# A change to a kernel

A Trainium2 kernel in raw Bass. Each change is traced through the code before it is run; then its result is given, and at the end why.

## The inputs

From the reference program:

~~~python
D_MODEL = 1024
BATCH = 1
SEQ = 1024
DEPTH = 2
DEC_BATCH = 8
DEC_SEQ = 4
PAST_LEN = 1024
PAGE_SIZE = 128
N_META = 16
N_A_LAYERS = (DEPTH + 1) // 2
N_C_LAYERS = DEPTH // 2
W_A = D_MODEL // 2
H_A = 8
DH_A = W_A // H_A
Q_BLOCK = 128
SB_BIAS_INIT = -6.0
W_B = D_MODEL // 2
POOL_WINDOWS = (2, 4, 8, 16)
POOL_GROUPS = len(POOL_WINDOWS)
POOL_GC = W_B // POOL_GROUPS
POOL_MAX = max(POOL_WINDOWS)
INNER_C = 2 * D_MODEL
H_C = 4
DH_C = INNER_C // H_C
CONV_W = 4
CHUNK = 128
EPS = 1e-6
F32 = jnp.float32
kernel_name = 'hybrid_stickbreak_pool_mlstm_decoder_step'
~~~

The reference program's inputs, by name, type and shape:

~~~text
x_prompt: float32 [1, 1024, 1024]
x_sample: float32 [8, 4, 1024]
cache_sb_k: float32 [1, 80, 128, 8, 64]
cache_sb_v: float32 [1, 80, 128, 8, 64]
page_table: int32 [8, 8]
state_pool: float32 [1, 8, 15, 512]
state_C: float32 [1, 8, 4, 512, 512]
state_n: float32 [1, 8, 4, 512]
state_m: float32 [1, 8, 4]
state_conv: float32 [1, 8, 3, 2048]
meta_tokens: float32 [16, 1024]
norm_g: float32 [2, 1024]
final_norm_g: float32 [1024]
w_in_a: float32 [1, 1024, 3072]
w_out_a: float32 [1, 1024, 1024]
sb_bias: float32 [1, 8]
w_pool: float32 [1, 4, 128, 128]
pool_scale: float32 [1, 512]
w_in_c: float32 [1, 1024, 4104]
b_gate_c: float32 [1, 8]
conv_w: float32 [1, 4, 2048]
conv_b: float32 [1, 2048]
w_q: float32 [1, 4, 512, 512]
w_k: float32 [1, 4, 512, 512]
w_v: float32 [1, 4, 512, 512]
skip_c: float32 [1, 2048]
outnorm_g: float32 [1, 2048]
w_out_c: float32 [1, 2048, 1024]
~~~

## The kernel

This version passes the check below. Parts that the changes do not touch are left out, as marked.

~~~python
from contextlib import ExitStack
import concourse.bass as bass
import numpy as np
from concourse import mybir
F32 = mybir.dt.float32
F32R = mybir.dt.float32r
I32 = mybir.dt.int32
BF16 = mybir.dt.bfloat16
ALU = mybir.AluOpType
ACT = mybir.ActivationFunctionType
P = 128
D = 1024
KD = D // P
META = 16
SEQ = 1024
B = 8
TS = 4
NS = B * TS
PROMPT = META + SEQ
R8 = 64
S0 = 32
T = PROMPT + R8
# ... lines 23 to 25 left out
WA = 512
HA = 8
DA = 64
PAIRS = HA // 2
PAST = 1024
PAGES = PAST // P
PW = (2, 4, 8, 16)
PRE = 15
# ... lines 34 to 37 left out
INNER = HC * DH
CW = 4
CP = CW - 1
KI = INNER // P
SQ = NS + META
XT = SQ + SEQ
XCH = ((0, 358), (358, 716), (716, XT))
GW = XT + NT + B + XT
NEG = -1e30
BANK = 512
# ... lines 48 to 79 left out
def tok(ap, i):
    return ap[:, META + P * i:META + P * (i + 1)] if i < NT else ap[:, PROMPT:T]
# ... lines 82 to 93 left out
class Space:
    def __init__(self, nc, ctx, stage):
        self.nc, self.ctx, self.stage, self.sems, self.place = nc, ctx, stage, [], {}
# ... lines 97 to 101 left out
    def sb(self, name, shape, dt=F32):
        self.place[name] = -(-self.nc.sbuf_base // 32) * 32
# ... lines 104 to 107 left out
    def over(self, old, name, shape, dt, skip=0):
        return self.nc.alloc_sbuf_tensor_at(f"{self.stage}_{name}", shape, dt, offset=self.place[old] + skip)
    def ps(self, name, shape):
        return self.ctx.enter_context(self.nc.psum_tensor(f"{self.stage}_{name}", shape, F32))
    def sem(self, name):
        self.sems.append(self.nc.alloc_semaphore(name=f"{self.stage}_{name}"))
        return self.sems[-1]
SBUF_TOP = 229344
XS = 4
KS = 4
WR = 3
# ... lines 119 to 137 left out
def even_input(nc, d, const, half, wcol, bias, biasN, table, x_bufs, work, vcol, prefT, xh, xl, mixT, qT, kT, v, kt, qS, kS, last_rows, pool_bufs, w, w_in, kt_out, v_out):
    u, win, wp, un, edge = pool_bufs
    with ExitStack() as ctx:
# ... lines 141 to 147 left out
        ps = s.ps("ps", [P, 8, BANK])
        const_in, landed, turned, constants_saved, g_in, edge_zero = (
            s.sem(n) for n in ("const_in", "landed", "turned", "constants_saved", "g_in", "edge_zero"))
        x_in = [s.sem(f"x_in{m}") for m in range(NT + 1)]
# ... lines 152 to 160 left out
        def x_rows(m):
# ... lines 162 to 190 left out
        def _(sp):
# ... lines 192 to 241 left out
            sp.dma_start(prompt[META:PROMPT].rearrange("(i p) c -> p i c", p=P), v[:, 0:NT, :]).then_inc(v_out, 16)
            sp.dma_start(prompt[0:META, :], v[0:META, NT, :]).then_inc(v_out, 16)
# ... lines 244 to 246 left out
        def _(pe):
# ... lines 248 to 299 left out
            def mix_window(n, g):
# ... lines 301 to 309 left out
                pe.matmul(rest[:, SC - 736:T - 736], wp[:, g, :], sample_u(ww), start=True, stop=True).then_inc(full, 1)
# ... lines 311 to 327 left out
            def values(h):
                for i in range(NT + 1):
# ... lines 330 to 332 left out
                    for k in range(KD):
                        if i == 0 and k % VK == 0:
                            pe.wait_ge(wl_done, NF + 1 + VP * h + k // VK + 1)
                        high, low = tok(xh[:, k, :], i), tok(xl[:, k, :], i)
# ... lines 337 to 370 left out
        def _(act):
            def high(t):
                act.wait_ge(w_in[t % WR], 16 * (t // WR + 1))
# ... lines 374 to 376 left out
            def high_pieces(tiles, count, freed):
                for t in tiles:
                    act.wait_ge(w_in[t % WR], 16 * (t // WR + 1))
# ... lines 380 to 406 left out
            def squares(m):
                rows = x_rows(m)
                act.wait_ge(x_in[m], 32 if x_order[m] == NT else 16)
# ... lines 410 to 414 left out
            def high_x(m):
                i = x_order[m]
                act.wait_ge(xt_full, m + 1)
                for b in range(2):
                    k = slice(4 * b, 4 * b + 4)
                    if i < NT:
                        act.activation(xh[:, k, META + P * i:META + P * (i + 1)], x_bank(m, b), ACT.Copy).then_inc(xh_done, 1)
                    else:
                        act.activation(xh[:, k, 0:META], x_bank(m, b)[:, :, 0:META], ACT.Copy)
                        act.activation(xh[:, k, PROMPT:T], x_bank(m, b)[:, :, 0:R8], ACT.Copy).then_inc(xh_done, 1)
            act.dma_start(g_row[:, :], d["norm_g"][0:1, :].to_broadcast([P, D])).then_inc(g_in, 16)
# ... lines 426 to 444 left out
        def _(dve):
            link = chain(dve, link_s)
            def low(t):
                dve.wait_ge(wh_done, t + 1)
                dve.tensor_tensor(wl[:, t % 2], w[:, t % WR], wh[:, t % 2].bitcast(F32), ALU.subtract).then_inc(wl_done, 1)
# ... lines 450 to 456 left out
            def windows(g):
# ... lines 458 to 470 left out
                dve.tensor_tensor(win[:, 0, PRE:2 * PRE], edge[:, :], uu[:, PRE:2 * PRE], ALU.subtract).then_inc(diff_done, 1)
# ... lines 472 to 499 left out
            def mean(m):
                rows, q = x_rows(m), m % 2
                dve.wait_ge(ss_ready, m + 1)
                dve.tensor_scalar(stat[0:rows, q, 1:2], stat[0:rows, q, 0:1], 1.0 / D, EPS, ALU.mult, ALU.add).then_inc(msq_ready, 1)
# ... lines 504 to 569 left out
def attention_steps(nc, d, const, half, biasB, biasN, biasR, biasR_in, mixT, qT, kT, v, kt_out, v_out, table, kp, k_in, vp, v_in0, v_early):
# ... lines 571 to 576 left out
    with ExitStack() as ctx:
# ... lines 578 to 581 left out
        ps = s.ps("ps", [P, 8, BANK])
        z_full, tail_done, sig_done, rest_done, a_done, t_full, t_done, o_full, o_done, one_set = (
            s.sem(n) for n in ("z_full", "tail_done", "sig_done", "rest_done", "a_done", "t_full", "t_done", "o_full", "o_done", "one_set"))
# ... lines 585 to 596 left out
        def _(sp):
# ... lines 598 to 601 left out
            for b in range(B // 2):
                for h in range(HA):
                    r = 32 * (h // 2) + 8 * b + TS * (h % 2)
                    sp.dma_start(biasR[r:r + TS, 0:1], d["sb_bias"][:, h:h + 1].to_broadcast([TS, 1])).then_inc(biasR_in, 16)
# ... lines 606 to 608 left out
            for p in range(PAIRS - 1):
                sp.wait_ge(z_full, 2 * (NT + 1) * (p + 1))
# ... lines 611 to 613 left out
        def _(pe):
            def scores(g):
                p, t = GROUPS[g]
                rows = R8 if t == 0 else P
                if g >= 1:
                    pe.wait_ge(sig_done, 2 * g)
# ... lines 620 to 629 left out
                for j in range(2):
# ... lines 631 to 635 left out
                    last.then_inc(z_full, 1)
# ... lines 637 to 649 left out
            def weigh(g):
# ... lines 651 to 658 left out
                for b in blocks:
                    for j in range(2):
                        last = pe.matmul(ps[DA * j:DA * (j + 1), output_bank(2 * g + j), 0:rows], v[:, b, P * p + DA * j:P * p + DA * (j + 1)], aT[:, j, b, 0:rows],
                                         start=(b == blocks[0]), stop=(b == NT))
                        if b == NT:
                            last.then_inc(o_full, 1)
# ... lines 665 to 673 left out
        def _(act):
            def tail(n):
                p, t, j = step(n)
                act.wait_ge(z_full, n + 1)
# ... lines 678 to 683 left out
            def sigmoids(n):
                p, t, j = step(n)
                rows, L, h = META if t == 0 else P, min(keys[t], 2 * BANK), 2 * p + j
                act.wait_ge(z_full, n + 1)
# ... lines 688 to 691 left out
                act.activation(neg[0:rows, n % PN, 0:L], z, ACT.Sigmoid, bias=biasN[0:rows, h:h + 1], scale=-1.0).then_inc(sig_done, 1)
            def copy_turned(n):
                p, t, j = step(n)
                rows = META if t == 0 else P
                if n >= 2:
                    act.wait_ge(o_full, n - 1)
# ... lines 698 to 718 left out
        def _(dve):
            dve.memset(aT[:, :, NT, :], 0.0).then_inc(one_set, 1)
            dve.memset(rest[:, :, :], 1.0).then_inc(one_set, 1)
            def weights(n):
                p, t, j = step(n)
                rows, L = META if t == 0 else P, keys[t]
                dve.wait_ge(sig_done, n + 1)
# ... lines 726 to 734 left out
            def output(n):
# ... lines 736 to 739 left out
                dve.wait_ge(o_full, n + 1)
# ... lines 741 to 751 left out
def load_pages(eng, table, cache, b, j0, n, dst, sem):
# ... lines 753 to 774 left out
        in_q = a >= q_at and b <= q_at + pair * done
        in_k = a >= k_at and b <= k_at + pair * done
        in_kt = a >= kt_at and b <= kt_at + 4 * 2 * (NT + 1) * P
        if not (in_q or in_k or in_kt):
            return False
    return True
# ... lines 781 to 787 stand in the diff
    units = [(BG * g + bb, f) for g in range(G) for f in (1, 0) for bb in range(BG)]
    assert KS == BG
    halves = [(g, f) for g in range(G) for f in (1, 0)]
    with ExitStack() as ctx:
# ... lines 792 to 810 stand in the diff
        @block.sync
        def _(sp):
            cache_k = d["cache_sb_k"].rearrange("l n p h c -> (l n) p (h c)")
# ... lines 814 to 822 stand in the diff
            cache_v = d["cache_sb_v"].rearrange("l n p h c -> (l n) p (h c)")
            load_first_pages(pool, table, cache_v, vp, SLOTS_FREE[-1], len(PAGE_LIST), (v_first, v_first))
            for n in range(0, PAGES, 2):
                if n:
                    pool.wait_ge(o_full, n)
                for bb in range(BG):
                    for j in PAGE_ORDER[n:n + 2]:
                        load_pages(pool, table, cache_v, BG + bb, j, 1, page_place(vp, 1, bb, j), v_last[n // HALF])
        @block.tensor
        def _(pe):
            def turn_page(u, pg):
                n = HALF * u + pg
                if pg == 0:
                    pe.wait_ge(k_in[u % KS], 16 * HALF * (u // KS + 1))
# ... lines 837 to 841 left out
            def scores(u):
# ... lines 843 to 848 left out
                if first and u >= 2 * BG:
                    pe.wait_ge(sig_done, u // BG - 1)
# ... lines 851 to 855 left out
                last.then_inc(z_full, 1)
# ... lines 857 to 870 left out
            def output(m):
# ... lines 872 to 878 left out
                if g == 0:
                    if f == 1:
                        pe.wait_ge(v_in, 16 * PAGES)
                        pe.wait_ge(v_early[0], 16 * HALF * (BG - 1))
                    else:
                        pe.wait_ge(v_early[1], 16 * (SLOTS_FREE[-1] - HALF * (BG - 1)))
# ... lines 885 to 887 left out
                for j in range(HALF * f, HALF * (f + 1)):
                    for bb in range(BG):
                        last = pe.matmul(ps[32 * bb:32 * (bb + 1), 7, :], aT[:, j, 32 * bb:32 * (bb + 1)], page_place(vp, g, bb, j)[:, 0, :], start=False, stop=(j == HALF - 1))
                    last.then_inc(o_full, 1)
# ... lines 892 to 900 left out
            for u in range(2 * B):
                for pg in range(HALF):
                    if u + 1 < 2 * B:
                        turn_page(u + 1, pg)
                scores(u)
                if u >= BG + 2 and u % BG == 2:
                    turn_weights(u // BG - 1)
                elif u >= BG + 2 and u % BG == 3:
# ... lines 909 to 917 stand in the diff
                n = HALF * u + pg
                act.wait_ge(kt_full, n + 1)
                if u >= 2 and pg == 1:
                    act.wait_ge(z_full, u - 1)
                act.activation(kT[:, u % 2, :, P * pg:P * (pg + 1)], ps[:, 4 + n % 2, :].rearrange("p (c r) -> p c r", r=P), ACT.Copy).then_inc(kt_odd, 1)
            def pages_of(m, dst):
                f = halves[m][1]
                return dst[:, BANK * f:BANK * (f + 1)], ps[:, f, :]
            def positive(m):
                act.wait_ge(z_full, BG * (m + 1))
# ... lines 928 to 933 left out
            def negative(m):
# ... lines 935 to 940 left out
                last.then_inc(sig_done, 1)
            def copy_weights(m):
                g, f = halves[m]
                if f == 1:
                    act.wait_ge(t_full, 3 * g + 1)
                    if g >= 1:
                        act.wait_ge(o_full, PAGES * (g - 1) + HALF)
                    act.activation(aN[S0:R8, :], ps[0:NS, 3, 0:P], ACT.Copy).then_inc(t_done, 1)
                elif g >= 1:
                    act.wait_ge(o_full, PAGES * g)
                act.wait_ge(t_full, 3 * g + 2 + m % 2)
                act.activation(aT[:, HALF * f:HALF * (f + 1), :], ps[:, 6, :].rearrange("p (j r) -> p j r", r=P), ACT.Copy).then_inc(t_done, 1)
            for u in range(2 * B):
                copy_key(u, 1)
                if u >= BG + 1 and u % BG == 1:
                    positive(u // BG - 1)
                copy_key(u, 3)
                if u >= BG + 1 and u % BG == 1:
# ... lines 959 to 967 stand in the diff
            dve.wait_ge(q_zero, 1)
            for c in range(PAIRS):
                for j in range(2):
                    z = qB[DA * j:DA * (j + 1), c, 0, TS * j:TS * j + 1]
                    dst = bass.AP(z.tensor, z.offset, [z.ap[0], [32 * BG, G], [32 + 8, BG], [1, TS]])
                    last = dve.tensor_copy(dst, qS[DA * j:DA * (j + 1), c, :].rearrange("p (g b t) -> p g b t", g=G, t=TS))
            last.then_inc(q_set, 1)
            dve.wait_ge(biasR_in, 16 * B // 2 * HA)
            dve.tensor_scalar(biasR[:, 1:2], biasR[:, 0:1], -1.0, None, ALU.mult).then_inc(bias_set, 1)
            link(dve.memset(rest[:, LK:LK + 1], 1.0))
            def copy_key(u, pg):
                n = HALF * u + pg
                dve.wait_ge(kt_full, n + 1)
                if u >= 2 and pg == 0:
                    dve.wait_ge(z_full, u - 1)
                dve.tensor_copy(kT[:, u % 2, :, P * pg:P * (pg + 1)], ps[:, 4 + n % 2, :].rearrange("p (c r) -> p c r", r=P)).then_inc(kt_even, 1)
            def new_scores(g):
                dve.wait_ge(z_full, 2 * BG * g + BG)
                if g >= 1:
                    dve.wait_ge(sig_done, 2 * g - 1)
                dve.tensor_tensor(zn[:, :], ps[:, 2, 0:NS], const[:, C_DEC + NS * g:C_DEC + NS * (g + 1)], ALU.add).then_inc(zn_set, 1)
            def products(m):
                c = span_of(m)
                start = 1.0 if m % 2 == 0 else rest[:, PAST // 2:PAST // 2 + 1]
                dve.wait_ge(sig_done, m + 1)
# ... lines 993 to 998 left out
            def save(g):
                dve.wait_ge(o_full, PAGES * (g + 1))
# ... lines 1001 to 1013 left out
            for u in range(2 * B):
# ... lines 1015 to 1019 left out
                    new_scores(m // 2)
                if m >= 0 and u % BG == 2:
                    products(m)
                copy_key(u, 2)
                if m >= 0 and u % BG == 2:
                    weights(m)
                if u == 3 * BG + 1:
# ... lines 1027 to 1035 stand in the diff
    "out_ks": (1, B, TS, HA, DA), "out_vs": (1, B, TS, HA, DA),
    "out_pool_p": (1, 1, PRE, WA), "out_pool_s": (1, B, PRE, WA),
    "out_C_p": (1, 1, HC, DH, DH), "out_C_s": (1, B, HC, DH, DH),
    "out_n_p": (1, 1, HC, DH), "out_n_s": (1, B, HC, DH),
    "out_m_p": (1, 1, HC), "out_m_s": (1, B, HC),
    "out_conv_p": (1, 1, CP, INNER), "out_conv_s": (1, B, CP, INNER),
# ... lines 1042 to 1052 left out
def load_gates(nc, sp, d, w, w_in):
    win = d["w_in_c"].rearrange("l (k p) c -> p (l k) c", p=P)
    with nc.allow_non_contiguous_dma(reason="gate weights are a few words per row"):
        for g in range(2):
            c0 = 2 * INNER + HC * g
            sp.dma_start(w[:, 0, :, S0 * g:S0 * g + HC], win[:, :, c0:c0 + HC]).then_inc(w_in[0], 16)
def load_input(sp, d, w, w_in, u):
    win = d["w_in_c"].rearrange("l (k p) c -> p (l k) c", p=P)
    c0 = P * ((u - 1) // 2) + (0 if u % 2 else INNER)
# ... lines 1062 to 1068 stand in the diff
        x, h = s.sb("x", [P, XS, D]), s.sb("h", [P, 2, D])
        sq, xn = s.sb("sq", [P, D]), s.sb("xn", [P, 2, D])
        s.skip_to(wo_at)
        s.sb("wo_a", [P, KD // 2, D])
        assert s.place["wo_a"] == wo_at
# ... lines 1074 to 1083 stand in the diff
        xt_full, high_done, xt_done = (s.sem(n) for n in ("xt_full", "high_done", "xt_done"))
        h_out = [s.sem("h_out0"), s.sem("h_out1")]
        block = ctx.enter_context(nc.Block())
        x_rows = d["x_prompt"].rearrange("b (i p) c -> (b i) p c", p=P)
# ... lines 1088 to 1095 stand in the diff
            return mixT[:, :, columns(i)]
        def tokl_all(i):
            return mixl[:, :, columns(i)]
        def wol_at_k(k):
# ... lines 1100 to 1110 stand in the diff
            load_gates(nc, sp, d, w, w_in)
            for u in range(1, WR):
                load_input(sp, d, w, w_in, u)
            for i in range(XS, NT):
                sp.wait_ge(h_ready, i - XS + 1)
                sp.dma_start(x[:, i % XS, :], x_rows[i]).then_inc(x_in[i % XS], 16)
            sp.wait_ge(h_ready, NT - XS + 1)
            sp.dma_start(x[0:META, 0, :], d["meta_tokens"]).then_inc(x_in[0], 16)
            sp.dma_start(x[S0:R8, 0, :], d["x_sample"].rearrange("b t c -> (b t) c")).then_inc(x_in[0], 16)
            sp.wait_ge(h_out[0], 16 * (NT // 2 + 1))
            sp.wait_ge(h_out[1], 16 * (NT // 2))
        @block.tensor
        def _(pe):
# ... lines 1124 to 1138 stand in the diff
                    for half in range(2):
                        for k in range(KD):
                            last = product(k, half)
                last.then_inc(y_full, 1)
            def turn(i):
                rows = rows_of[i]
# ... lines 1145 to 1159 left out
        def _(act):
# ... lines 1161 to 1168 left out
            def high(i):
                act.wait_ge(xt_full, i + 1)
                for b in range(2):
                    k = slice(4 * b, 4 * b + 4)
                    if i < NT:
                        act.activation(xh[:, k, SQ + P * i:SQ + P * (i + 1)], bank(i, b), ACT.Copy).then_inc(high_done, 1)
                    else:
                        act.activation(xh[:, k, 0:NS], bank(i, b)[:, :, S0:R8], ACT.Copy)
                        act.activation(xh[:, k, NS:SQ], bank(i, b)[:, :, 0:META], ACT.Copy).then_inc(high_done, 1)
            def high_mix(i):
                rows = rows_of[i]
# ... lines 1180 to 1190 stand in the diff
                squares(i)
                root(i)
                if i + 2 <= NT:
                    high_mix(i + 2)
                high(i)
        @block.vector
        def _(dve):
            def add(i):
# ... lines 1199 to 1202 left out
                dve.wait_ge(x_in[i % XS], 16 * (i // XS + 1) + 16 * (i == NT))
                dve.tensor_tensor(h[0:rows, q, :], x[0:rows, i % XS, :], yp[0:rows, q, :, :].rearrange("p a n -> p (a n)"), ALU.add).then_inc(h_ready, 1)
            def normalise(i):
                q, rows = i % 2, rows_of[i]
                dve.wait_ge(ss_ready, i + 1)
                dve.tensor_scalar(stat[0:rows, q, 1:2], stat[0:rows, q, 0:1], 1.0 / D, EPS, ALU.mult, ALU.add).then_inc(msq_ready, 1)
# ... lines 1209 to 1216 left out
            def low(i):
                for b in range(2):
                    k = slice(4 * b, 4 * b + 4)
                    dve.wait_ge(high_done, 2 * i + b + 1)
                    if i < NT:
                        c = slice(SQ + P * i, SQ + P * (i + 1))
                        last = dve.tensor_tensor(xl[:, k, c], bank(i, b), xh[:, k, c].bitcast(F32), ALU.subtract)
                    else:
                        dve.tensor_tensor(xl[:, k, 0:NS], bank(i, b)[:, :, S0:R8], xh[:, k, 0:NS].bitcast(F32), ALU.subtract)
                        last = dve.tensor_tensor(xl[:, k, NS:SQ], bank(i, b)[:, :, 0:META], xh[:, k, NS:SQ].bitcast(F32), ALU.subtract)
# ... lines 1227 to 1238 stand in the diff
                add(i)
                normalise(i)
                if i + 2 <= NT:
                    low_mix(i + 2)
                low(i)
        @block.gpsimd
        def _(pool):
            pool.memset(w[:, 0], 0.0).then_inc(gate_zero, 1)
            for i in range(NT + 1):
                rows = rows_of[i]
                pool.wait_ge(h_ready, i + 1)
                pool.dma_start(h_dram[i, 0:rows], h[0:rows, i % 2, :]).then_inc(h_out[i % 2], 16)
# ... lines 1251 to 1257 left out
def odd_input(nc, d, const, wcol, low, rest, mid, xh, xl, cols, metaw, decay8, gate_dram, x_dram, ca_dram, a_dram, b_dram, w, w_in, xr, hw, hwl, hwh, first, pre_out):
# ... lines 1259 to 1261 left out
    with ExitStack() as ctx:
# ... lines 1263 to 1277 left out
        ps = s.ps("ps", [P, 8, BANK])
# ... lines 1279 to 1389 left out
        def _(act):
            def high(t):
                act.wait_ge(w_in[t % WR], 16 * (t // WR + 1) + 16 * (t % WR == 0))
# ... lines 1393 to 1462 left out
        def _(dve):
            link = chain(dve, link_s)
            def low_weights(t):
# ... lines 1466 to 1468 left out
                dve.tensor_tensor(wl[:, t % 2], w[:, t % WR], wh[:, t % 2].bitcast(F32), ALU.subtract).then_inc(wl_done, 1)
# ... lines 1470 to 1503 left out
            def low_first():
                for k in range(KH):
                    dve.wait_ge(whv0, k + 1)
                    dve.tensor_tensor(hwl[:, 0, k, :], hw[:, 0, k, :], hwh[:, 0, k, :].bitcast(F32), ALU.subtract).then_inc(wlv0, 1)
# ... lines 1508 to 1579 left out
def heads(nc, d, const, cols, metaw, decay8, gate_dram, x_dram, ca_dram, num_dram, a_dram, b_dram, mv, den, mid_at, low_at, xr, w, wl, wh, first, pre_out, ahead, ahead_in, ahead_high, tail):
# ... lines 1581 to 1584 left out
    with ExitStack() as ctx:
# ... lines 1586 to 1615 left out
        xl, xh = s.over("xr", "xl", [P, KH, XT], F32R), s.over("kz", "xh", [P, KH, XT], F32R)
# ... lines 1617 to 1624 left out
        ps = s.ps("ps", [P, 8, BANK])
        c_in, ub_in, ws_in, n_in, wq_in = (s.sem(n) for n in ("c_in", "ub_in", "ws_in", "n_in", "wq_in"))
        x_in, wv_in, wk_in = first
# ... lines 1628 to 1668 left out
        def _(sp):
            def load_x(e):
                sp.wait_ge(v_full, NV * e)
                sp.dma_start(xr[:, :, :], head_tokens(x_dram, e)).then_inc(x_in, 16)
# ... lines 1673 to 2089 left out
        def _(dve):
# ... lines 2091 to 2183 left out
            def low_scores(e, c):
                x, n = (c + 2) % 3, (NT + 2) * e
                if c == 0:
# ... lines 2187 to 2189 left out
                    dve.tensor_tensor(sTl[0:SQ, 1, :], sT[0:SQ, 1, :], sTh[0:SQ, 1, :].bitcast(F32), ALU.subtract).then_inc(sl_done, 1)
                dve.wait_ge(sh_done, n + c + 3)
                dve.tensor_tensor(sTl[:, x, :], sT[:, x, :], sTh[:, x, :].bitcast(F32), ALU.subtract).then_inc(sl_done, 1)
            def low_keys(e, c):
                dve.wait_ge(kh_done, NT * e + c + 1)
                dve.scalar_tensor_tensor(kwl[:, c % 2, :], ps[:, 1, :], hcol(Q_STATE, c, e), kwh[:, c % 2, :].bitcast(F32), ALU.mult, ALU.subtract).then_inc(kl_done, 1)
# ... lines 2196 to 2332 left out
WA_K = 4
HA_K = 2
def odd_output(nc, d, const, cols, h_dram, num_dram, a_dram, b_dram, mid_at, ahead, ahead_in, tail):
    with ExitStack() as ctx:
        s = Space(nc, ctx, "post")
        wo_b, woh_b = s.sb("wo_b", [P, KI - WA_K, D]), s.sb("woh_b", [P, KI - HA_K, D], F32R)
# ... lines 2339 to 2342 left out
        s.sb("wo_a", [P, WA_K + HA_K, D])
# ... lines 2344 to 2354 left out
        wo_a, wol_a, woh_a = ahead[3:]
        wol_b = s.over("wo_b", "wol_b", [P, KI - WA_K, D], F32R)
        ol = [s.over(f"a{j}", f"ol{j}", [P, KI, P], F32R) for j in range(2)]
        oh = [s.over(f"b{j}", f"oh{j}", [P, KI, P], F32R) for j in range(2)]
        ps = s.ps("ps", [P, 8, BANK])
        wo_in = [s.sem(f"wo_in{j}") for j in range((KI - WA_K) // 2)]
# ... lines 2361 to 2363 left out
        woh_done, wol_done, hn_done, t_full, t_done, o_done, oh_done, ol_done = (
            s.sem(n) for n in ("woh_done", "wol_done", "hn_done", "t_full", "t_done", "o_done", "oh_done", "ol_done"))
# ... lines 2366 to 2384 left out
        def place(i):
# ... lines 2386 to 2392 left out
        def wo_at(k):
            return wo_a[:, k, :] if k < WA_K else wo_b[:, k - WA_K, :]
        def wol_at(k):
            return wol_a[:, k, :] if k < WA_K else wol_b[:, k - WA_K, :]
        @block.sync
        def _(sp):
            def load(i):
                j, (_, c) = i % 2, rows_at(i)
                sp.wait_ge(t_full, HC * (2 if i == 1 else place(i - 2) + 1))
# ... lines 2402 to 2422 left out
            for j in range((KI - WA_K) // 2):
                k = slice(WA_K + 2 * j, WA_K + 2 * j + 2)
                sp.dma_start(wo_b[:, 2 * j:2 * j + 2, :], src_w[:, k, :]).then_inc(wo_in[j], 16)
# ... lines 2426 to 2428 left out
            sp.dma_start(g[:, :], d["final_norm_g"].rearrange("(o c) -> o c", o=1).to_broadcast([P, D])).then_inc(g_in, 16)
# ... lines 2430 to 2434 left out
        def _(pool):
            yp = d["out_yp"].rearrange("b (i p) c -> (b i) p c", p=P)
# ... lines 2437 to 2443 left out
        def _(pe):
# ... lines 2445 to 2454 left out
            def project(i, half):
# ... lines 2456 to 2463 left out
                for k in range(KI):
                    if half == 0:
                        pe.wait_ge(ol_done, HC * i + k // KH + 1)
                    high, low = oh[i % 2][:, k, :], ol[i % 2][:, k, :]
# ... lines 2468 to 2480 left out
            def sample_raw(k):
                pe.wait_ge(wo_in[(k - WA_K) // 2], 16)
# ... lines 2483 to 2490 left out
            def project_first():
                for k in range(KI):
# ... lines 2493 to 2497 left out
                        sample_groups("high", 0)
                        sample_groups("low", 0)
                    elif k == 10:
                        sample_groups("high", 2)
                        sample_groups("low", 2)
                    if k >= HA_K:
                        pe.wait_ge(wol_done, k - HA_K + 1)
                    pe.wait_ge(ol_done, k // KH + 1)
                    high, low = oh[0][:, k, :], ol[0][:, k, :]
# ... lines 2507 to 2525 left out
        def _(act):
# ... lines 2527 to 2532 left out
            def high_output(i, e):
                rows, _ = rows_at(i)
                k = slice(KH * e, KH * (e + 1))
                act.wait_ge(o_done, HC * place(i) + e + 1)
                act.activation(oh[i % 2][:, k, 0:rows], a[i % 2][:, k, 0:rows], ACT.Copy).then_inc(oh_done, 1)
            def high_weights(k):
                if k == HA_K:
                    heads_stored(act)
                if k >= WA_K and k % 2 == 0:
                    act.wait_ge(wo_in[(k - WA_K) // 2], 16)
                act.activation(woh_at(k), wo_at(k), ACT.Copy).then_inc(woh_done, 1)
# ... lines 2544 to 2551 left out
            def root(i):
                rows, _ = rows_at(i)
                j = place(i) % 2
                act.wait_ge(msq_done, place(i) + 1)
# ... lines 2556 to 2589 left out
        def _(dve):
# ... lines 2591 to 2605 left out
            def low_output(i, e):
# ... lines 2607 to 2609 left out
                dve.tensor_tensor(ol[j][:, k, 0:rows], a[j][:, k, 0:rows], oh[j][:, k, 0:rows].bitcast(F32), ALU.subtract).then_inc(ol_done, 1)
# ... lines 2611 to 2616 left out
            def low_weights(k):
                dve.wait_ge(woh_done, k - HA_K + 1)
                if k >= WA_K:
                    dve.wait_ge(raw_used, (k - WA_K) // 2 + 1)
                dve.tensor_tensor(wol_at(k), wo_at(k), woh_at(k).bitcast(F32), ALU.subtract).then_inc(wol_done, 1)
# ... lines 2622 to 2635 left out
            def finish(i):
# ... lines 2637 to 2639 left out
                dve.tensor_scalar(stat[0:rows, j, 1:2], stat[0:rows, j, 0:1], 1.0 / D, EPS, ALU.mult, ALU.add).then_inc(msq_done, 1)
# ... lines 2641 to 2674 left out
def program(nc, d, h_dram, gate_dram, x_dram, ca_dram, a_dram, b_dram, num_dram):
    with ExitStack() as ctx:
        s = Space(nc, ctx, "all")
        const = s.sb("const", [P, C_W])
        half = s.sb("half", [P, 2 * P], BF16)
        vcol, wcol, biasB, biasN = s.sb("vcol", [P, V_ROWS]), s.sb("wcol", [P, W_KINDS, KI]), s.sb("biasB", [P, HA]), s.sb("biasN", [P, HA])
        biasR, biasR_in = s.sb("biasR", [P, 2]), s.sem("biasR_in")
# ... lines 2682 to 2684 left out
        w_in = [s.sem(f"w_in{j}") for j in range(WR)]
        we_in, k_in = ([s.sem(f"{n}{j}") for j in range(r)] for n, r in (("we_in", WR), ("k_in", KS)))
        v_in, v_early = s.sem("v_in"), [s.sem("v_early0"), s.sem("v_early1")]
        wo_in = [s.sem(f"wo_a_in{j}") for j in range(KD // 2)]
# ... lines 2689 to 2691 left out
        first = [s.sem(n) for n in ("x_in", "wv_in", "wk_in")]
        pre_out = [[s.sem(f"{n}{j}") for j in range(2)] for n in ("x_out", "ca_out", "a_out", "b_out")] + [s.sem(n) for n in ("rows_out", "whv0", "wlv0")]
        ahead_in = [s.sem(n) for n in ("num_in0", "a_in0", "b_in0", "wo_in")]
        ahead_high = s.sem("ahead_high")
        tail = ([s.sem(f"cs_out{j}") for j in range(CSR)], [s.sem("num_out0"), s.sem("num_out1")], s.sem("c_out"), s.sem("n_out"), s.sem("snum_out"), s.sem("last_out"))
        with ExitStack() as ctx_x:
            sx = Space(nc, ctx_x, "x")
            xnT = sx.sb("xnT", [P, KD, T])
            xe, xh = sx.over("xnT", "xe", [P, KD, T], F32R), sx.over("xnT", "xh", [P, KD, XT], F32R)
            kp = xnT.rearrange("p k t -> p (k t)")[:, 0:KS * PAGES // 2 * WA].rearrange("p (s j c) -> p s j c", s=KS, c=WA)
            with ExitStack() as ctx0:
                s0 = Space(nc, ctx0, "even")
                mixT = s0.sb("mixT", [P, KD, T])
                prefT = s0.sb("prefT", [P, 4, B * PRE])
                qS, kS = (s0.sb(n, [P, PAIRS, NS]) for n in ("qS", "kS"))
                last_rows, table = s0.sb("last_rows", [PRE, WA]), s0.sb("table", [1, B * PAGES], I32)
                with ExitStack() as ctx_v:
                    sv = Space(nc, ctx_v, "val")
                    v = sv.sb("v", [P, NT + 1, WA])
                    with ExitStack() as ctx_q:
                        sq = Space(nc, ctx_q, "qk")
                        qT, kT, kt = sq.sb("qT", [P, PAIRS, T]), sq.sb("kT", [P, PAIRS, T]), sq.sb("kt", [P, 2, NT + 1, P])
                        with ExitStack() as ctx_l:
                            sl = Space(nc, ctx_l, "lo")
                            sl.sb("room", [P, KD, T])
                            xl = sl.over("room", "xl", [P, KD, T], F32R)
# ... lines 2718 to 2724 left out
                            even_input(nc, d, const, half, wcol, biasB, biasN, table, x_bufs, work, vcol, prefT, xe, xl, mixT, qT, kT, v, kt, qS, kS, last_rows, pool_bufs, w, we_in, kt_out, v_out)
                        vpages = nc.alloc_sbuf_tensor_at("all_vpages", [P, len(SLOTS), WA], F32, offset=sq.place["qT"])
                        vmore = nc.alloc_sbuf_tensor_at("all_vmore", [P, PAGES, WA], F32, offset=sv.place["v"])
                        vp = (vp0, vpages, vmore)
                        assert page_slots_free(sq.place["qT"], sq.place["kT"], sq.place["kt"])
                        attention_steps(nc, d, const, half, biasB, biasN, biasR, biasR_in, mixT, qT, kT, v, kt_out, v_out, table, kp, k_in, vp, v_in, v_early)
                    with ExitStack() as ctx2:
# ... lines 2732 to 2746 stand in the diff
                    xr_at, hw_at = mid_at, mid_at + 4 * KH * XT
                    num_at, a_at, b_at, wo_at = (mid_at + 4 * INNER * n for n in range(4))
                    xr = nc.alloc_sbuf_tensor_at("all_xr", [P, KH, XT], F32, offset=xr_at)
                    hw = nc.alloc_sbuf_tensor_at("all_hw", [P, 2, KH, DH], F32, offset=hw_at)
                    hwl = nc.alloc_sbuf_tensor_at("all_hwl", [P, 2, KH, DH], F32R, offset=hw_at)
                    hwh = nc.alloc_sbuf_tensor_at("all_hwh", [P, 2, KH, DH], F32R, offset=hw_at + 4 * 2 * KH * DH)
                    assert hw_at + 4 * 2 * KH * DH + 4 * KH * DH <= mid_at + 4 * 10 * XT
                    ahead = (nc.alloc_sbuf_tensor_at("all_num0", [P, INNER], F32, offset=num_at),
                             nc.alloc_sbuf_tensor_at("all_a0", [P, KI, P], F32, offset=a_at),
                             nc.alloc_sbuf_tensor_at("all_b0", [P, KI, P], F32, offset=b_at),
# ... lines 2757 to 2763 stand in the diff
                low = s1.sb("low", [P, 8 * XT])
                assert s1.place["low"] == s3.place["xl_room"]
                mid = s1.sb("mid", [P, 11 * XT])
                assert s1.place["mid"] == mid_at
                low_at = s1.place["low"]
                odd_input(nc, d, const, wcol, low, rest, mid, xh, xl, cols, metaw, decay8, gate_dram, x_dram, ca_dram, a_dram, b_dram,
                          w, w_in, xr, hw, hwl, hwh, first, pre_out)
        heads(nc, d, const, cols, metaw, decay8, gate_dram, x_dram, ca_dram, num_dram, a_dram, b_dram, mv, den, mid_at, low_at, xr, hw, hwl, hwh, first, pre_out, ahead, ahead_in, ahead_high, tail)
        odd_output(nc, d, const, cols, h_dram, num_dram, a_dram, b_dram, mid_at, ahead, ahead_in, tail)
def kernel(**inputs):
# ... lines 2774 to 2781 left out
        return nc.dram_tensor(name, shape, F32, kind="Internal").ap()
    h_dram, gate_dram, num_dram = internal("h_dram", (NT + 1, P, D)), internal("gate_dram", (HC, GW)), internal("num_dram", (NT + 1, P, INNER))
# ... lines 2784 to 2787 left out
~~~

## The check

Each version is built for the chip and then run in the instruction-level simulator with its race detector on. The run must end, and the outputs must be finite and agree with the reference within bounds. A version can fail by a data race, a semaphore race, a deadlock, NaN or inf, wrong values, a read of memory that it has not written, or a refusal by the build. The simulator fills memory that was never written with NaN and refuses most reads of bytes that still belong to an earlier tile.

## Change 1, to the kernel above

~~~diff
--- before.py
+++ after.py
@@ -781,7 +781,7 @@
 def load_first_pages(eng, table, cache, vp, n0, n1, sems):
     for bb, j in PAGE_LIST[n0:n1]:
         load_pages(eng, table, cache, bb, j, 1, page_place(vp, 0, bb, j), sems[0 if j >= HALF_PAGES else 1])
-def decode_attention(nc, d, const, biasR, biasR_in, mixT, qS, kS, v, table, kp, k_in, vp, v_in, v_early, wo_in):
+def decode_attention(nc, d, const, biasR, biasR_in, mixT, qS, kS, v, table, kp, k_in, vp, v_in, v_early, wo_raw, mixl, wo_in, first_wo, ps):
     G, BG = 2, B // 2
     HALF = PAGES // 2
     LK = PAST + NS
@@ -792,19 +792,19 @@
         s = Space(nc, ctx, "dec")
         qB = s.sb("qB", [P, PAIRS, B, HA * TS])
         kT = s.sb("kT", [P, 2, PAIRS, HALF * P])
-        wo_a = s.over("kT", "wo_a", [P, KD // 2, D], F32)
+        woh, wol, mh = first_wo(s.place["kT"], s.place["qB"])
         zn = s.sb("zn", [P, NS])
         pos, neg, a = s.sb("pos", [P, LK]), s.sb("neg", [P, LK]), s.sb("a", [P, LK])
         rest = s.sb("rest", [P, LK + 1])
         aT = s.sb("aT", [P, PAGES, P])
         aN = s.sb("aN", [R8, P])
         oS = s.sb("oS", [P, WA])
-        ps = s.ps("ps", [P, 8, BANK])
         q_zero, q_set, bias_set = (s.sem(n) for n in ("q_zero", "q_set", "bias_set"))
         v_first, v_last = s.sem("v_first"), [s.sem("v_last0"), s.sem("v_last1")]
         kt_even, kt_odd = s.sem("kt_even"), s.sem("kt_odd")
         kt_full, z_full, zn_set, sig_done, link_s, a_done, t_full, t_done, o_full, o_saved, ot_full, o_done = (
             s.sem(n) for n in ("kt_full", "z_full", "zn_set", "sig_done", "link", "a_done", "t_full", "t_done", "o_full", "o_saved", "ot_full", "o_done"))
+        mh_set, ml_set, woh_set, wol_set = (s.sem(n) for n in ("mh_set", "ml_set", "woh_set", "wol_set"))
         block = ctx.enter_context(nc.Block())
         def span_of(m):
             return slice(PAST // 2, LK) if m % 2 == 0 else slice(0, PAST // 2)
@@ -814,9 +814,9 @@
             for u, (b, f) in enumerate(units[KS:], KS):
                 sp.wait_ge(z_full, u - KS + 1)
                 load_pages(sp, table, cache_k, b, HALF * f, HALF, kp[:, u % KS], k_in[u % KS])
-            sp.wait_ge(z_full, 2 * B)
-            for j in range(2):
-                sp.dma_start(wo_a[:, 2 * j:2 * j + 2, :], d["w_out_a"].rearrange("l (k p) c -> p (l k) c", p=P)[:, 2 * j:2 * j + 2, :]).then_inc(wo_in[j], 16)
+            for j in range(KD // 2):
+                sp.wait_ge(z_full, 2 * B - KS + 1 + j)
+                sp.dma_start(wo_raw[:, 2 * j:2 * j + 2, :], d["w_out_a"].rearrange("l (k p) c -> p (l k) c", p=P)[:, 2 * j:2 * j + 2, :]).then_inc(wo_in[j], 16)
         @block.gpsimd
         def _(pool):
             pool.memset(qB[:, :, :, :], 0.0).then_inc(q_zero, 1)
@@ -909,9 +909,21 @@
                     output(u // BG - 1)
                 if u == 3 * BG:
                     turn_output(0)
+            def product(k):
+                pe.wait_ge(wol_set, k + 1)
+                if k == 0:
+                    pe.wait_ge(ml_set, 1)
+                    pe.wait_ge(sig_done, 4)
+                for half in range(2):
+                    out, c = ps[:, half, :], slice(BANK * half, BANK * (half + 1))
+                    pe.matmul(out, mh[:, k, :], woh[:, k, c], start=(k == 0), stop=False)
+                    pe.matmul(out, mh[:, k, :], wol[:, k, c], start=False, stop=False)
+                    pe.matmul(out, tok(mixl[:, k, :], 0), woh[:, k, c], start=False, stop=False)
             turn_weights(3)
             output(3)
+            product(0)
             turn_output(1)
+            product(1)
         @block.scalar
         def _(act):
             def copy_key(u, pg):
@@ -959,9 +971,20 @@
                     negative(u // BG - 1)
                 if u >= BG + 3 and u % BG == 3:
                     copy_weights(u // BG - 1)
+            def high_weights(k):
+                if k % 2 == 0:
+                    act.wait_ge(wo_in[k // 2], 16)
+                if k == 0:
+                    act.wait_ge(o_full, PAGES + 2)
+                act.activation(woh[:, k, :], wo_raw[:, k, :], ACT.Copy).then_inc(woh_set, 1)
             positive(3)
             negative(3)
+            act.activation(mh[:, :, :], mixT[:, :, META:META + P], ACT.Copy).then_inc(mh_set, 1)
+            high_weights(0)
+            high_weights(1)
             copy_weights(3)
+            high_weights(2)
+            high_weights(3)
         @block.vector
         def _(dve):
             link = chain(dve, link_s)
@@ -1027,9 +1050,14 @@
                     outputs(0)
             products(3)
             weights(3)
+            dve.wait_ge(mh_set, 1)
+            dve.tensor_tensor(mixl[:, :, META:META + P], mixT[:, :, META:META + P], mh[:, :, :].bitcast(F32), ALU.subtract).then_inc(ml_set, 1)
+            for k in range(KD // 2):
+                dve.wait_ge(woh_set, k + 1)
+                dve.tensor_tensor(wol[:, k, :], wo_raw[:, k, :], woh[:, k, :].bitcast(F32), ALU.subtract).then_inc(wol_set, 1)
             save(1)
             outputs(1)
-    return wo_a, s.place["kT"]
+    return s.place["kT"], woh, wol, mh
 _OUTS = {
     "out_yp": (1, SEQ, D), "out_ys": (B, TS, D),
     "out_kp": (1, 1, PROMPT, HA, DA), "out_vp": (1, 1, PROMPT, HA, DA),
@@ -1062,7 +1090,7 @@
     sp.dma_start(w[:, u % WR], win[:, :, c0:c0 + P]).then_inc(w_in[u % WR], 16)
 def head_tokens(t, e):
     return t.rearrange("(h k) p c -> h p k c", k=KH)[e]
-def norm1_stage(nc, d, const, mixT, mixl, woh, xh, xl, h_dram, w, w_in, wo_a, wo_at, wo_in):
+def norm1_stage(nc, d, const, mixT, mixl, woh, xh, xl, h_dram, w, w_in, wo_raw, wol_a, mh0, wo_at, wo_in, ps):
     XS = 4
     with ExitStack() as ctx:
         s = Space(nc, ctx, "norm1")
@@ -1074,10 +1102,10 @@
         g = s.sb("g", [P, D])
         stat = s.sb("stat", [P, 2, 2])
         wo_b = s.sb("wo_b", [P, KD // 2, D])
-        wol_a, wol_b = s.over("wo_a", "wol_a", [P, KD // 2, D], F32R), s.over("wo_b", "wol_b", [P, KD // 2, D], F32R)
+        wol_b = s.over("wo_b", "wol_b", [P, KD // 2, D], F32R)
         mh = s.sb("mh", [P, 2, KD, P], F32R)
         mh_done, ml_done, woh_done, wol_done = (s.sem(n) for n in ("mh_done", "ml_done", "woh_done", "wol_done"))
-        yp, tp = s.ps("yp", [P, 2, 2, BANK]), s.ps("tp", [P, 2, 2, BANK])
+        yp, tp = (ps[:, c:c + 4, :].rearrange("p (a b) n -> p a b n", b=2) for c in (0, 4))
         x_in = [s.sem(f"x_in{j}") for j in range(XS)]
         g_in, y_full, h_ready, gate_zero = (s.sem(n) for n in ("g_in", "y_full", "h_ready", "gate_zero"))
         ss_ready, msq_ready, rms_ready, rstd_ready, xn_ready = (s.sem(n) for n in ("ss_ready", "msq_ready", "rms_ready", "rstd_ready", "xn_ready"))
@@ -1088,8 +1116,6 @@
         rows_of = [P] * NT + [R8]
         def bank(i, b):
             return tp[:, i % 2, b, :].rearrange("p (k r) -> p k r", r=P)
-        def wo_at_k(k):
-            return wo_a[:, k, :] if k < KD // 2 else wo_b[:, k - KD // 2, :]
         def columns(i):
             return slice(META + P * i, META + P * (i + 1)) if i < NT else slice(PROMPT, T)
         def tok_all(i):
@@ -1100,11 +1126,7 @@
             return wol_a[:, k, :] if k < KD // 2 else wol_b[:, k - KD // 2, :]
         @block.sync
         def _(sp):
-            for j in range(2, KD // 2):
-                sp.dma_start(wo_b[:, 2 * j - 4:2 * j - 2, :], d["w_out_a"].rearrange("l (k p) c -> p (l k) c", p=P)[:, 2 * j:2 * j + 2, :]).then_inc(wo_in[j], 16)
-                if j == 2:
-                    sp.dma_start(x[:, 0, :], x_rows[0]).then_inc(x_in[0], 16)
-            for i in range(1, XS):
+            for i in range(XS):
                 sp.dma_start(x[:, i, :], x_rows[i]).then_inc(x_in[i], 16)
             sp.dma_start(g[:, :], d["norm_g"][1:2, :].to_broadcast([P, D])).then_inc(g_in, 16)
             sp.wait_ge(gate_zero, 1)
@@ -1124,15 +1146,17 @@
             def project(i):
                 q, rows = i % 2, rows_of[i]
                 def product(k, half):
-                    high, low = mh[:, q, k, 0:rows], tok(mixl[:, k, :], i)
+                    high, low = (mh0[:, k, :] if i == 0 else mh[:, q, k, 0:rows]), tok(mixl[:, k, :], i)
                     out, c = yp[0:rows, q, half, :], slice(BANK * half, BANK * (half + 1))
                     pe.matmul(out, high, woh[:, k, c], start=(k == 0), stop=False)
                     pe.matmul(out, high, wol_at_k(k)[:, c], start=False, stop=False)
                     return pe.matmul(out, low, woh[:, k, c], start=False, stop=(k == KD - 1))
-                pe.wait_ge(ml_done, i + 1)
+                if i >= 1:
+                    pe.wait_ge(ml_done, i)
                 if i == 0:
-                    for k in range(KD):
-                        pe.wait_ge(wol_done, k + 1)
+                    for k in range(2, KD):
+                        if k >= KD // 2:
+                            pe.wait_ge(wol_done, k - KD // 2 + 1)
                         for half in range(2):
                             last = product(k, half)
                 else:
@@ -1180,11 +1204,10 @@
                 if i >= 2:
                     act.wait_ge(y_full, i - 1)
                 act.activation(mh[:, i % 2, :, 0:rows], tok_all(i), ACT.Copy).then_inc(mh_done, 1)
-            high_mix(0)
-            for k in range(KD):
+            for k in range(KD // 2, KD):
                 if k % 2 == 0:
                     act.wait_ge(wo_in[k // 2], 16)
-                act.activation(woh[:, k, :], wo_at_k(k), ACT.Copy).then_inc(woh_done, 1)
+                act.activation(woh[:, k, :], wo_raw[:, k, :], ACT.Copy).then_inc(woh_done, 1)
                 if k == 5:
                     high_mix(1)
             for i in range(NT + 1):
@@ -1227,12 +1250,11 @@
                 last.then_inc(xt_done, 1)
             def low_mix(i):
                 rows = rows_of[i]
-                dve.wait_ge(mh_done, i + 1)
+                dve.wait_ge(mh_done, i)
                 dve.tensor_tensor(tokl_all(i), tok_all(i), mh[:, i % 2, :, 0:rows].bitcast(F32), ALU.subtract).then_inc(ml_done, 1)
-            low_mix(0)
-            for k in range(KD):
-                dve.wait_ge(woh_done, k + 1)
-                dve.tensor_tensor(wol_at_k(k), wo_at_k(k), woh[:, k, :].bitcast(F32), ALU.subtract).then_inc(wol_done, 1)
+            for k in range(KD // 2, KD):
+                dve.wait_ge(woh_done, k - KD // 2 + 1)
+                dve.tensor_tensor(wol_at_k(k), wo_raw[:, k, :], woh[:, k, :].bitcast(F32), ALU.subtract).then_inc(wol_done, 1)
                 if k == 6:
                     low_mix(1)
             for i in range(NT + 1):
@@ -2732,15 +2754,22 @@
                         s2 = Space(nc, ctx2, "paged")
                         s2.sb("vpages", [P, len(SLOTS), WA])
                         assert s2.place["vpages"] == sq.place["qT"]
-                        wo_a, wo_a_at = decode_attention(nc, d, const, biasR, biasR_in, mixT, qS, kS, v, table, kp, k_in, vp, v_in, v_early, wo_in)
+                        mixl = s0.over("mixT", "mixl", [P, KD, T], F32R)
+                        wo_raw = nc.alloc_sbuf_tensor_at("all_wo_raw", [P, KD, D], F32, offset=sx.place["xnT"])
+                        assert kp.shape == (P, KS, PAGES // 2, WA) and KS * PAGES // 2 * WA == KD * D
+                        def first_wo(wol_at, mh_at):
+                            return (nc.alloc_sbuf_tensor_at("norm_woh", [P, KD, D], F32R, offset=sv.place["v"]),
+                                    nc.alloc_sbuf_tensor_at("all_wol0", [P, KD // 2, D], F32R, offset=wol_at),
+                                    nc.alloc_sbuf_tensor_at("all_mh0", [P, KD, P], F32R, offset=mh_at))
+                        ps = s0.ps("ps", [P, 8, BANK])
+                        wo_a_at, woh, wol_a, mh0 = decode_attention(nc, d, const, biasR, biasR_in, mixT, qS, kS, v, table, kp, k_in, vp, v_in, v_early, wo_raw, mixl, wo_in, first_wo, ps)
                 with ExitStack() as ctx3:
                     s3 = Space(nc, ctx3, "norm")
                     s3.sb("xl_room", [P, KD, XT])
-                    woh = s3.over("xl_room", "woh", [P, KD, D], F32R)
                     xl_at = s0.place["mixT"] - 4 * NS
                     assert xl_at >= sx.place["xnT"] + 4 * KD * XT
                     xl = nc.alloc_sbuf_tensor_at("norm_xl", [P, KD, T], F32R, offset=xl_at)
-                    mixl = s0.over("mixT", "mixl", [P, KD, T], F32R)
+                    assert s3.place["xl_room"] == sv.place["v"]
                     rest = nc.alloc_sbuf_tensor_at("norm_rest", [P, 1136], F32, offset=s0.place["prefT"])
                     assert s0.place["prefT"] + 4 * 1136 <= s3.place["xl_room"]
                     mid_at = -(-nc.sbuf_base // 32) * 32
@@ -2757,7 +2786,7 @@
                              nc.alloc_sbuf_tensor_at("all_wo_a", [P, WA_K, D], F32, offset=wo_at),
                              nc.alloc_sbuf_tensor_at("all_wol_a", [P, WA_K, D], F32R, offset=wo_at),
                              nc.alloc_sbuf_tensor_at("all_woh_a", [P, HA_K, D], F32R, offset=wo_at + 4 * WA_K * D))
-                    norm1_stage(nc, d, const, mixT, mixl, woh, xh, xl, h_dram, w, w_in, wo_a, wo_a_at, wo_in)
+                    norm1_stage(nc, d, const, mixT, mixl, woh, xh, xl, h_dram, w, w_in, wo_raw, wol_a, mh0, wo_a_at, wo_in, ps)
             with ExitStack() as ctx1:
                 s1 = Space(nc, ctx1, "low")
                 s1.skip_to(s3.place["xl_room"])
~~~

### Trace

1. The diff, hunk by hunk.
- `decode_attention` gains `wo_raw`, `mixl`, `first_wo`, `ps`. New names: `woh` over `v`, `wol` over `kT`, `mh` over `qB`. Four new semaphores.
- SP loads all of `w_out_a` into `wo_raw` (over `kp`) in four DMAs on `wo_in[0..3]`.
- PE `product(0)`, `product(1)` open groups in banks 0 and 1.
- ACT writes `mh` and `woh[0..3]`. DVE writes `mixl` tile 0 and `wol[0..3]`.
- `norm1_stage`: `yp`, `tp` become views of `ps`. The `wo_b` loads, `high_mix(0)` and `low_mix(0)` go. `project(0)` starts at k = 2. Counts are shifted.
- `program`: allocations and two asserts.

2. Constants and build checks. HALF = 4, BG = KS = 4, 16 units. `KS * PAGES // 2 * WA` = 16·512 = 8192 = `KD * D`. `xl_room` opens in `ctx3` after `ctx_v` closes, at the base where `v` began, so that assert holds. `ps` is allocated after `attention_steps` has freed its banks and lives until `ctx0` closes, before `odd_input` allocates 8 banks. `norm1_stage` allocates no PSUM now. The new operands: F32R from ACT Copy, DVE subtract on SBUF, matmul [128,128]×[128,512] into one bank. All are legal.

3. `wo_raw` over `kp`. One `kp` slot is 4·512·4 = 8192 B; two k rows of `wo_raw` are 2·4096 = 8192 B. DMA j fills slot j, last used by unit 12 + j. `z_full` counts one per `scores(u)` (`positive` waits `BG * (m + 1)`). The wait is 16 − 4 + 1 + j = 13 + j, met by `scores(12 + j)`. The slot's readers are the `turn_page(12 + j, pg)` calls, issued one trip earlier. The Trainium skill, TensorE page, states that matmuls start and end in program order. Slot reuse is closed, and the `k_in` wait in `turn_page` orders the earlier DMA write too.

4. `mh` over `qB`: 8·128·4 = 4096 B, and `qB` is 4·8·32·4 = 4096 B. The writer is the activation after `negative(3)`. `positive(3)` earlier on ACT waits `z_full >= 16`, so `scores(15)` is complete. Columns 16..144 of `mixT` were written in earlier blocks.

5. `wol` over `kT`: 16384 B each. The PE reads of `kT` end at `scores(15)`. DVE waits `woh_set`, incremented by ACT after its `z_full >= 16` wait, so the reads and the copies feeding them precede the write.

6. `mixl` tile 0 in place over `mixT`. DVE waits `mh_set`, so ACT has read those columns first. `product(0)` waits `ml_set`. `outputs(g)` is left out; it concerns sample tokens.

7. Banks 0 and 1. ACT reads them through `pages_of(m)`. `negative` increments `sig_done` once per half (`products` waits `m + 1`), so 4 means `negative(3)` is done, and `product(0)` waits for 4. Half 3 has f = 0; bank 1 was last read in half 2. The banks of `turn_output(1)` are left out; printed uses are 2 (new scores), 3 and 6 (turns), 4 and 5 (keys), 7 (output). `start=(k == 0)` is set once per bank, and `project(0)` continues at k = 2 with start false and stops at k = 7.

8. `woh` over `v`. `woh[k]` covers bytes 4096k..4096(k+1) from `sv.place["v"]`. `vmore` is [P, 8, 512] at the same offset: page p at 2048p..2048(p+1), total 16384 B. So `woh[0..3]` covers exactly `vmore`, and `v[:, NT, :]` at 16384..18432 lies under `woh[4]`, written only in the next block. Does PE still read `vmore` when ACT overwrites it?

`o_full` counts: each `output(m)` increments once per j, 4 per half. Half 0 gives 1..4, half 1 gives 5..8, half 2 (g = 1, f = 1) 9..12, half 3 (g = 1, f = 0) 13..16. This agrees with `save` waiting `PAGES * (g + 1)`. The new wait is `PAGES + 2` = 10: pages j = 4, 5 of group 1 consumed.

The Pool loads give the matching pattern. For n = 0 there is no wait; for n = 2, 4, 6 the wait is `o_full >= n`. Group 1 has 32 pages. The later three batches reuse places freed by group 0's pages as they are consumed. The first batch, `PAGE_ORDER[0:2]` × 4 sequences = 8 pages, needs a free place at once, and `vmore` holds 8 pages. With f = 1 first and j ascending, the first two consumed are j = 4, 5, finished at count 10. The number fits: 8 + 2. `page_place` and `PAGE_ORDER` are left out, so this mapping is not confirmed by a printed line.

A competing reading: `pe.wait_ge(v_in, 16 * PAGES)` shows `vp0` as another 8-page region. Group 0 needs 32 places: `vp0` 8, and the rest in `vpages` or `vmore`. `qT`, `kT`, `kt` span 2·17408 + 9216 = 44032 B, at most 21 pages of 2048 B. 8 + 21 = 29 < 32, so `vpages` and `vp0` may not hold group 0, and `load_first_pages(..., SLOTS_FREE[-1], len(PAGE_LIST))` could use `vmore`. However `vpages` may extend beyond `kt`, as `page_slots_free` admits places outside those three. `len(SLOTS)` is left out; both readings stay possible, the first matching the count.

9. Deadlock check at the tail. ACT: `high_weights(0)` needs `wo_in[0]` (z_full 13) and `o_full >= 10`, from `output(2)` at u = 15, which needs `copy_weights(2)` at u = 15, earlier on ACT. DVE: `weights(3)`, then `mh_set`, `woh_set` 1..4. `woh_set` 3 follows `copy_weights(3)`, which needs `t_full` from `turn_weights(3)`, needing `weights(3)`. PE: `product(0)` needs `wol_set` 1, available. `turn_output(1)` needs `save(1)`, after `wol[3]`; those need ACT work, and `output(3)` ahead on PE, not dependent on it. `product(1)` needs `wol_set` 2. No cycle.

10. `norm1_stage` counts. `mh_done`: `high_mix(1)` gives 1, `low_mix(i)` waits i. `ml_done`: `low_mix(1)` gives 1, `project(i)` waits i. `woh_done` 1..4 for k = 4..7, DVE waits k − 3; `wol_done` likewise. `wo_in[2]`, `wo_in[3]` are waited at k = 4, 6, one DMA each. `x_in[0]` still gets one first load. k = 2, 3 read `woh`, `wol_a`, `mh0`, written under those names in the previous block.

11. `wo_raw` lies over `xnT`, which `xh` also covers. `high(0)` writes `xh` after `xt_full >= 1`, which follows `project(0)`, which waited `wol_done >= 4`; all `wo_raw` reads are then done.

12. `mh0` lifetime in `norm1_stage`. It sits at `qB`, directly below `kT` = `wo_at`: bytes `wo_at` − 4096..`wo_at`. There `x` (16384), `h`, `sq`, `xn` precede `skip_to(wo_at)`. From `v`: `qB` is at 18432 + 2048·len(SLOTS). The norm buffers start after `xl_room` 8·1072·4 = 34304 and take 16384 + 8192 + 4096 + 8192 = 36864, ending at 71168. With 24 slots `qB` is 67584..71680, `wo_at` 71680, overlapping `xn[:, 1]` (67072..71168). `xn` is written in `normalise`, after `add(i)` waits on the projection; by then `project(0)` is complete. `x` ends at 50688, clear of `mh0`. The `x` loads, now starting at once, also miss `woh` (ends 32768). This fit supports 24 slots: 8 + 24 = 32 for group 0, leaving `vmore` for the first batch of group 1, as step 8 first read.

13. Weighing. No fault is shown by the printed lines; counts, banks and aliases close. The riskiest new access is ACT's write of `woh[0..3]` over `vmore`, closed by `act.wait_ge(o_full, PAGES + 2)` under the 24-slot reading. A race there, or on the bank used by `turn_output(1)`, is the remaining risk. The forecast is a pass.

Verdict before the run: it passes the check (chance of passing: 70 in 100).

### Result

The version passed the check. It also gave the right result on a Trainium2 chip.

## Why change 1 passed

A near version read memory that it had not written, or went out of bounds:

~~~text
RuntimeError: Attempt to read data for sbuf tensor norm_woh_8085 (id: 74) accessed memory that's potentially conflicting with
  - all_woh0_5903 (line 2762, 
~~~

From that version to this one:

~~~diff
--- before.py
+++ after.py
@@ -782,5 +782,5 @@
     for bb, j in PAGE_LIST[n0:n1]:
         load_pages(eng, table, cache, bb, j, 1, page_place(vp, 0, bb, j), sems[0 if j >= HALF_PAGES else 1])
-def decode_attention(nc, d, const, biasR, biasR_in, mixT, qS, kS, v, table, kp, k_in, vp, v_in, v_early, wo_raw, mixl, wo_in, first_wo):
+def decode_attention(nc, d, const, biasR, biasR_in, mixT, qS, kS, v, table, kp, k_in, vp, v_in, v_early, wo_raw, mixl, wo_in, first_wo, ps):
     G, BG = 2, B // 2
     HALF = PAGES // 2
@@ -800,5 +800,4 @@
         aN = s.sb("aN", [R8, P])
         oS = s.sb("oS", [P, WA])
-        ps = s.ps("ps", [P, 8, BANK])
         q_zero, q_set, bias_set = (s.sem(n) for n in ("q_zero", "q_set", "bias_set"))
         v_first, v_last = s.sem("v_first"), [s.sem("v_last0"), s.sem("v_last1")]
@@ -1059,5 +1058,5 @@
             save(1)
             outputs(1)
-    return s.place["kT"], mh
+    return s.place["kT"], woh, wol, mh
 _OUTS = {
     "out_yp": (1, SEQ, D), "out_ys": (B, TS, D),
@@ -1092,5 +1091,5 @@
 def head_tokens(t, e):
     return t.rearrange("(h k) p c -> h p k c", k=KH)[e]
-def norm1_stage(nc, d, const, mixT, mixl, woh, xh, xl, h_dram, w, w_in, wo_raw, mh0, wo_at, wo_in):
+def norm1_stage(nc, d, const, mixT, mixl, woh, xh, xl, h_dram, w, w_in, wo_raw, wol_a, mh0, wo_at, wo_in, ps):
     XS = 4
     with ExitStack() as ctx:
@@ -1104,8 +1103,8 @@
         stat = s.sb("stat", [P, 2, 2])
         wo_b = s.sb("wo_b", [P, KD // 2, D])
-        wol_a, wol_b = s.over("wo_a", "wol_a", [P, KD // 2, D], F32R), s.over("wo_b", "wol_b", [P, KD // 2, D], F32R)
+        wol_b = s.over("wo_b", "wol_b", [P, KD // 2, D], F32R)
         mh = s.sb("mh", [P, 2, KD, P], F32R)
         mh_done, ml_done, woh_done, wol_done = (s.sem(n) for n in ("mh_done", "ml_done", "woh_done", "wol_done"))
-        yp, tp = s.ps("yp", [P, 2, 2, BANK]), s.ps("tp", [P, 2, 2, BANK])
+        yp, tp = (ps[:, c:c + 4, :].rearrange("p (a b) n -> p a b n", b=2) for c in (0, 4))
         x_in = [s.sem(f"x_in{j}") for j in range(XS)]
         g_in, y_full, h_ready, gate_zero = (s.sem(n) for n in ("g_in", "y_full", "h_ready", "gate_zero"))
@@ -2760,12 +2759,12 @@
                         assert kp.shape == (P, KS, PAGES // 2, WA) and KS * PAGES // 2 * WA == KD * D
                         def first_wo(wol_at, mh_at):
-                            return (nc.alloc_sbuf_tensor_at("all_woh0", [P, KD // 2, D], F32R, offset=sv.place["v"]),
+                            return (nc.alloc_sbuf_tensor_at("norm_woh", [P, KD, D], F32R, offset=sv.place["v"]),
                                     nc.alloc_sbuf_tensor_at("all_wol0", [P, KD // 2, D], F32R, offset=wol_at),
                                     nc.alloc_sbuf_tensor_at("all_mh0", [P, KD, P], F32R, offset=mh_at))
-                        wo_a_at, mh0 = decode_attention(nc, d, const, biasR, biasR_in, mixT, qS, kS, v, table, kp, k_in, vp, v_in, v_early, wo_raw, mixl, wo_in, first_wo)
+                        ps = s0.ps("ps", [P, 8, BANK])
+                        wo_a_at, woh, wol_a, mh0 = decode_attention(nc, d, const, biasR, biasR_in, mixT, qS, kS, v, table, kp, k_in, vp, v_in, v_early, wo_raw, mixl, wo_in, first_wo, ps)
                 with ExitStack() as ctx3:
                     s3 = Space(nc, ctx3, "norm")
                     s3.sb("xl_room", [P, KD, XT])
-                    woh = s3.over("xl_room", "woh", [P, KD, D], F32R)
                     xl_at = s0.place["mixT"] - 4 * NS
                     assert xl_at >= sx.place["xnT"] + 4 * KD * XT
@@ -2788,5 +2787,5 @@
                              nc.alloc_sbuf_tensor_at("all_wol_a", [P, WA_K, D], F32R, offset=wo_at),
                              nc.alloc_sbuf_tensor_at("all_woh_a", [P, HA_K, D], F32R, offset=wo_at + 4 * WA_K * D))
-                    norm1_stage(nc, d, const, mixT, mixl, woh, xh, xl, h_dram, w, w_in, wo_raw, mh0, wo_a_at, wo_in)
+                    norm1_stage(nc, d, const, mixT, mixl, woh, xh, xl, h_dram, w, w_in, wo_raw, wol_a, mh0, wo_a_at, wo_in, ps)
             with ExitStack() as ctx1:
                 s1 = Space(nc, ctx1, "low")
~~~

The change splits one product across two stages. `decode_attention` writes `woh[:, k, :]` and `wol[:, k, :]` for k = 0..3 and accumulates k = 0, 1 in banks 0 and 1. `project(0)` of `norm1_stage` goes on at k = 2 and reads rows 2 and 3, which it does not write itself. This holds because both stages use the same tensors: `first_wo` allocates `"norm_woh", [P, KD, D]` once, `return s.place["kT"], woh, wol, mh` hands the handles on, and `yp, tp` are views of the one `ps`.

The near version wrote those rows as `"all_woh0"` and read them through a second tensor, `s3.over("xl_room", "woh", [P, KD, D], F32R)`. The message names that pair: a read of `norm_woh_8085` conflicting with `all_woh0_5903`. The rule comes from the message and the check: the simulator refuses most reads, under one tensor, of bytes written under another laid over them. The first such read is likely `woh[:, 2, c]` in `project(0)`. Its fresh `wol_a` and `yp` would likely have met the same refusal (not run). The kernel before the change also had that `s3.over` line; there `norm1_stage` wrote every row under that name before reading.

The write of `woh` over `vmore` is guarded by `act.wait_ge(o_full, PAGES + 2)`; the race detector and the chip run both accepted it.

The trace in hindsight. Step 10 decided it: k = 2, 3 read tensors "written under those names in the previous block". Step 7 covered the groups carried on in `ps`.

Step 12 is unconfirmed in "after `add(i)` waits on the projection": the printed wait in `add` is on `x_in`; any wait on `y_full` is left out. Step 8 is false in "2·17408 + 9216 = 44032 B": T is 1104, so `qT` and `kT` take 17664 B each and the three span 44544 B, which is still at most 21 pages. Step 8 also says that `page_slots_free` admits places outside those three; its printed lines return False for such a place, and any exception is left out. Steps 8 and 12 rested on left-out `page_place`, `PAGE_ORDER` and a guessed 24 slots; steps 6 and 7 on left-out `outputs` and `turn_output`.

The pass settles that no race was found on `vmore`, on `mh0` or on the banks of `turn_output(1)`. It does not confirm the slot count.

To carry over. When a change moves the first writes of a buffer into an earlier stage, check that the later stage reads them through the same tensor handle, in SBUF and PSUM alike, and not through a new allocation at the same offset.
